# A change to a kernel

A Trainium2 kernel in raw Bass. Each change is traced through the code before it is run; then its result is given, and at the end why.

## The inputs

From the reference program:

~~~python
D_MODEL = 1024
BATCH = 1
SEQ = 256
DEPTH = 2
GRID_W = 64
CTX_LEN = 256
N_MIXERS = 4
N_MOD = 9
BLOCK_Q = 128
ROPE_BASE = 10000.0
EPS = 1e-6
NEG_INF = -1e30
D_FF = 2816
GQA_HEADS = 16
GQA_KV_HEADS = 4
GQA_HEAD_DIM = 64
GQA_WINDOW = 128
DIFF_HEADS = 8
DIFF_HEAD_DIM = 64
HGRN_HEADS = 8
HGRN_KEY_DIM = 128
HGRN_VAL_DIM = D_MODEL // HGRN_HEADS
HGRN_CHUNK = 64
MLA_HEADS = 16
MLA_Q_LORA = 256
MLA_KV_LORA = 256
MLA_NOPE = 64
MLA_ROPE = 32
MLA_V_DIM = 64
RET_HEADS = 4
RET_DK = 128
RET_DV = 128
RET_CHUNK = 128
RET_THETA = 10000.0
DIL_HEADS = 8
DIL_DH = 64
DIL_PATTERNS = ((128, 1), (512, 4), (2048, 16))
DIL_BLOCK = 128
ROPE_THETA = 500000.0
ROT_DIM = DIL_DH // 4
GLA_HEADS = 4
GLA_DK = (D_MODEL // 2) // GLA_HEADS
GLA_DV = D_MODEL // GLA_HEADS
GLA_LOWRANK = 16
GLA_TAU = 16.0
GLA_CHUNK = 64
FFN_HIDDEN = 2816
EVEN_IN = sum(EVEN_SIZES)
EVEN_MIX = RET_HEADS * RET_DV + DIL_HEADS * DIL_DH
GLA_IN = sum(GLA_SIZES)
GLA_MIX = GLA_HEADS * GLA_DV
def setup_inputs(seed=0):
    out = dict(first_inputs(seed))
    for name, value in second_inputs(seed + 1).items():
        if name != "x":
            out[name + "_2"] = value
    return out
def setup_inputs(seed=0):
    import zlib
    import numpy as np
    out = dict(_drawn_inputs(seed))
    spreads = {}
    factors = {'gqa_sinks': 8.0, 'diff_subln_w': 2.794, 'gla_b_a_2': 2.782}
    for name, (base, spread) in spreads.items():
        noise = np.random.default_rng([zlib.crc32(name.encode()), seed]).standard_normal(out[name].shape)
        drawn = base * np.exp(spread * noise) if base else spread * noise
        out[name] = jnp.asarray(drawn.astype(out[name].dtype))
    for name, factor in factors.items():
        out[name] = (out[name] * factor).astype(out[name].dtype)
    return out
~~~

## The kernel

This version passes the check below. Parts that the changes do not touch are left out, as marked.

~~~python
import math
from contextlib import ExitStack
import numpy as np
import concourse.bass as bass
from concourse import mybir
F32 = mybir.dt.float32
F32R = mybir.dt.float32r
U32 = mybir.dt.uint32
ACTF = mybir.ActivationFunctionType
ALU = mybir.AluOpType
AX = mybir.AxisListType
P = 128
S = 256
D = 1024
DT = D // P
FF = 2816
FT = FF // P
KH = FT // 2
NMOD = 9
EPS = 1e-6
NEG = -1e30
H_GQA, KV_GQA, HD = 16, 4, 64
H_DIFF = 8
# ... lines 24 to 31 stand in the diff
    for base in range(0, P, period):
        for block in range(0, dim, 2 * half):
            for j in range(half):
                lo, hi = base + block + j, base + block + half + j
# ... lines 36 to 38 left out
def rope_angles(kind):
    pos = np.arange(S, dtype=np.float32)
    if kind == "axial":
        inv = (10000.0 ** (-np.arange(0, 32, 2, dtype=np.float32) / 32)).astype(np.float32)
        row, col = np.floor(pos / 64), pos % 64
        ang = np.concatenate([row[:, None] * inv, row[:, None] * inv, col[:, None] * inv, col[:, None] * inv], -1)
        return np.tile(ang, (1, 2)).T
    if kind == "ret":
# ... lines 47 to 56 left out
    for kind in ("axial", "ret", "dil"):
# ... lines 58 to 84 left out
    c["gla_mask"] = np.tile(inside, (1, 2)).astype(np.uint32)
    return {k: np.ascontiguousarray(v.astype(v.dtype if v.dtype == np.uint32 else np.float32)) for k, v in c.items()}
COLS = {"norm_w": 48, "final_norm_w": 8, "ada_b": 144, "pre2": 16, "mix2": 16, "post2": 16, "final2": 8,
        "subln": 1, "sinks": 16}
# ... lines 89 to 97 stand in the diff
    with ctx:
        def sem(name):
            return ctx.enter_context(nc.semaphore(name))
        def sb(name, shape, dt=F32, stack=ctx):
            return stack.enter_context(nc.sbuf_tensor(name, shape, dt))
        xT = sb("xT", [P, DT, 2 * S])
        XH = sb("XH", [P, DT, 2 * S], F32R)
        XL = sb("XL", [P, DT, 2 * S], F32R)
        raw = sb("raw", [P, 4, KH, P])
        WH = sb("WH", [P, 4, KH, P], F32R)
        WL = sb("WL", [P, 4, KH, P], F32R)
        mods = sb("mods", [P, 2 * ADA_TILES, 2])
        scaleA = sb("scaleA", [P, 2, 3, DT, 2])
        gates = sb("gates", [P, 2, 3, DT, 2])
        halves = sb("halves", [P, 2, DT])
        cols = sb("cols", [P, N_COLS])
        csil = sb("csil", [P, DT, 2])
        ones_d = sb("ones_d", [P, P])
        ones_e = sb("ones_e", [P, P])
        ones_1 = sb("ones_1", [P, P])
        ident = sb("ident", [P, P])
        sq = sb("sq", [P, 2, 2 * S])
# ... lines 120 to 123 left out
        eps = sb("eps", [P, 1])
        token = sb("token", [P, 16])
        def arena(*specs):
            stack = ExitStack()
# ... lines 128 to 134 stand in the diff
        rope_t = lambda n: [(f"{n}_cos", [P, S], F32), (f"{n}_sin", [P, S], F32), (f"{n}_rot", [P, P], F32)]
        (g_proj, g_ks, g_vn, g_o, g_mask, g_swap, g_rt, g_nsink, g_cos, g_sin, g_rot, *g_att) = arena(
            ("g_proj", [P, 12, 2 * S], F32), ("g_ks", [P, 2, 2 * S], F32), ("g_vn", [P, 4, 256], F32),
            ("g_o", [P, 4, 1024], F32), ("g_mask", [P, 2, 512], F32), ("g_swap", [P, P], F32), ("g_rt", [P, 2, S], F32),
            ("g_nsink", [P, 16], F32), *rope_t("g"), *att_tiles("g"))
        (d_q, d_kv, d_vn, d_o, d_ss, d_rt, d_lam, d_lw, d_zero, d_cos, d_sin, d_rot, *d_att) = arena(
# ... lines 141 to 143 left out
        (r_proj, r_vn, r_o, l_o, r_rt, r_mask, r_dmask, r_sm, r_cos, r_sin, r_rot, l_cos, l_sin, l_rot, *l_att) = arena(
# ... lines 145 to 147 left out
        (a_proj, a_vn, a_kn, a_o, a_la, a_zm, a_b, a_el, a_st, a_sm, a_sum, a_mask, a_low, a_w2, a_ba,
         a_wr, a_wh, a_wl) = arena(
# ... lines 150 to 154 left out
            ("a_wr", [P, DT, P], F32), ("a_wh", [P, DT, P], F32R), ("a_wl", [P, DT, P], F32R))
        a_eb = a_zm[:, :, :].rearrange("p a (h n) -> p (a h) n", h=2)
        a_en = a_b
# ... lines 158 to 168 stand in the diff
        piece_done = sem("piece_done")
        act_bank = sem("act_bank")
        dve_bank = sem("dve_bank")
# ... lines 172 to 175 left out
        sq_sum = sem("sq_sum")
# ... lines 177 to 179 left out
        n_low = sem("n_low")
# ... lines 181 to 185 left out
        def rows(w):
            return w.rearrange("(k p) n -> p k n", p=P)
        gemms = []
        state = {"p0": 0, "e0": 0, "r0": 0, "norms": 0, "hid": 0, "split": 0}
        steps = []
        def add(g):
            g.p0, g.e0, g.r0 = state["p0"], state["e0"], state["r0"]
            state["p0"] += 4 * g.iters
            if g.kind == "res":
                state["r0"] += (2 if g.k == KH else 4) * g.iters
            else:
                state["e0"] += g.iters
            gemms.append(g)
            steps.append(("gemm", g))
            return g
        def x_in(k, t):
# ... lines 202 to 204 left out
        def norm(t, weight, shift=None, mode="split"):
            n = dict(i=state["norms"], t=t, weight=weight, shift=shift, mode=mode, h0=state["split"],
                     last=gemms[-1] if gemms and steps[-1][0] != "norm" else None)
            state["norms"] += 1
            state["split"] += DT if mode == "split" else 0
            steps.append(("norm", n))
            return n
        def ada_norm(l, n, t):
            return norm(t, lambda k, half: scaleA[:, l, n, k, half:half + 1],
                        lambda k, half: mods[:, l * ADA_TILES + 3 * n * DT + k, half:half + 1])
# ... lines 215 to 224 stand in the diff
            steps.append(("ffn_end", None))
        def proj(n, w, iters, t, dst, col0=0):
            w = rows(w)
            return add(Gemm("proj", iters, DT, t, lambda i, b: w[:, :, bass.ds(i * 512 + (col0 + P * b), P)],
                            x_in, lambda k: (n_low, n["h0"] + k + 1), dst=dst))
        def out_proj(w, t, ready, gate):
            w = rows(w)
            return add(Gemm("res", 2, DT, t, lambda i, b: w[:, :, bass.ds(i * 512 + P * b, P)],
                            x_in, ready, gate=gate))
        gate1 = lambda l, n: (lambda d, half: gates[:, l, n, bass.ds(d, 1), half:half + 1].rearrange("p o h -> p (o h)"))
        gate2 = lambda n: (lambda d, half: halves[:, n, bass.ds(d, 1)])
        mix_out = [sem(f"mix_out{m}") for m in range(4)]
        dil_out = sem("dil_out")
# ... lines 238 to 256 stand in the diff
            ffn(n, S, gate2(0), A["ffn_pre_w_gate_2"][l], A["ffn_pre_w_up_2"][l], A["ffn_pre_w_down_2"][l])
            n = plain_norm("mix2", l)
            if l == 0:
                mixer(2, n, [(A["ab_w_in_2"][0], 7, S, r_proj, 0)], A["ab_w_out_2"][0], S, gate2(1))
            else:
                mixer(3, n, [(A["gla_w_in_2"][0], 6, S, a_proj, 0)], A["gla_w_out_2"][0], S, gate2(1))
            n = plain_norm("post2", l)
            ffn(n, S, gate2(0), A["ffn_post_w_gate_2"][l], A["ffn_post_w_up_2"][l], A["ffn_post_w_down_2"][l])
        plain_norm("final2", 0, "out")
        following = {id(g): nxt for g, nxt in zip(gemms, gemms[1:] + [None])}
        def res_tile(g, i, b):
            return i * 2 + b // 2 if g.k == KH else i * 4 + b
# ... lines 269 to 304 left out
        class Att:
            def __init__(self, name, jobs, tiles, cols_o, onat, sink=False, x0=0, out=None, squares=None):
                self.jobs, (self.s, self.p, self.pt, self.small) = jobs, tiles
                self.cols, self.sink, self.onat, self.x0, self.squares = cols_o, sink, onat, x0, squares
                self.scores = sem(f"{name}_scores")
                self.max = sem(f"{name}_max")
                self.exp = sem(f"{name}_exp")
                self.norm = sem(f"{name}_norm")
                self.turned = sem(f"{name}_turned")
                self.pt_ready = sem(f"{name}_pt_ready")
                self.o_done = sem(f"{name}_o_done")
                self.o_read = sem(f"{name}_o_read")
                self.o_turned = sem(f"{name}_o_turned")
                self.o_high = sem(f"{name}_o_high")
                self.o_free = out
                self.squared = sem(f"{name}_squared")
# ... lines 321 to 363 left out
        class HeadNorm:
            def __init__(self, name, data, chunks, joined, centre, gate, x0, out, scale=None):
                self.data, self.chunks, self.joined, self.centre = data, chunks, joined, centre
                self.gate, self.x0, self.out, self.scale = gate, x0, out, scale
                self.mean = sem(f"{name}_mean")
                self.centred = sem(f"{name}_centred")
                self.squared = sem(f"{name}_squared")
                self.var = sem(f"{name}_var")
                self.root = sem(f"{name}_root")
                self.gated = sem(f"{name}_gated")
                self.high = sem(f"{name}_high")
                self.sig = sem(f"{name}_sig")
# ... lines 376 to 384 left out
        for kind, what in steps:
            if kind == "gemm":
                seen = what
            if kind == "mix":
                last_proj[what] = seen
# ... lines 390 to 397 left out
            total += 16 * len(consts[m])
            tables_at[m] = total
        turn_before_mix = {0: 2, 1: 5, 2: 8, 3: 11}
# ... lines 401 to 416 stand in the diff
                    for b in range(4):
                        if g.p0 > 0 or not isinstance(i, int):
                            sp.wait_ge(split_done, 4 * it + (b - 3))
                        sp.dma_start(raw[:, b, 0:g.k, :], g.src(i, b)).then_inc(raw_ready[b], 16)
                load(0)
                with sp.Fori(1, g.iters) as i:
                    load(i)
        @block.gpsimd
        def _(pool):
            pool.dma_start(cols[:, :], A["cols"]).then_inc(in_loaded, 16)
# ... lines 427 to 433 stand in the diff
                        pool.wait_ge(gs["zero"], 1)
                        pool.dma_start(a_wr[:, :, 0:GLA_R], rows(A["gla_w_in_2"][0])[:, :, 3072:3072 + GLA_R]).then_inc(tables, 16)
                    else:
# ... lines 437 to 461 stand in the diff
                down = g.k == KH
                if g.kind == "res":
                    out = bank[4 + (b // 2 if down else b % 2)]
                    if not down or a == 0:
                        r = g.r0 + (2 * i + b // 2 if down else 4 * i + b)
                        pe.wait_ge(res_done, r + 1)
                else:
                    out = bank[b]
                    pe.wait_ge(dve_bank if a else act_bank, 2 * (g.e0 + i) + (1 + b // 2))
                for k in range(g.k):
                    kk = k + (KH * a if down else 0)
                    if first and (b < 2 if down else b == 0):
                        pe.wait_ge(*g.ready(kk))
                    high, low = g.rhs(kk, g.t)
                    start = k == 0 and (a == 0 or not down)
                    stop = k == g.k - 1 and (a == 1 or not down)
                    o = out[:, 0:g.t]
                    nc.tensor.matmul(o, WH[:, b, k, :], high, start=start, stop=False)
                    nc.tensor.matmul(o, WH[:, b, k, :], low, start=False, stop=False)
                    last = nc.tensor.matmul(o, WL[:, b, k, :], high, start=False, stop=stop)
                last.then_inc(piece_done, 1)
# ... lines 483 to 489 stand in the diff
                for k in range(DT):
                    pe.wait_ge(sq_ready, DT * n["i"] + k + 1)
                    nc.tensor.matmul(bank[6][:, 0:n["t"]], ones_d[:, :], sq[:, k % 2, 0:n["t"]], start=(k == 0),
                                     stop=(k == DT - 1)).then_inc(sq_sum, 1)
            def banks_free(g):
                pe.wait_ge(act_bank, 2 * (g.e0 + g.iters) + 2)
                pe.wait_ge(dve_bank, 2 * (g.e0 + g.iters) + 2)
                pe.wait_ge(res_done, g.r0 + 2)
            def rotate(m):
                for n, (src, tile, rot, _, _) in enumerate(ropes[m]):
                    if n >= 4:
                        pe.wait_ge(rot_read[m], n - 3)
                    nc.tensor.matmul(bank[n % 4][:, 0:S], rot[:, :], src[:, tile, 0:S], start=True,
# ... lines 503 to 582 left out
            def mix1():
# ... lines 584 to 593 left out
                for h in range(H_DIFF):
                    pe.wait_ge(dif_scaled, 1 + h // 4)
                    for t in range(2):
                        c0 = (h % 2) * S + t * P
# ... lines 598 to 624 left out
            def mix3():
# ... lines 626 to 639 left out
                for h in range(H_GLA):
                    for t in range(2):
                        c0 = (h % 2) * S + t * P
# ... lines 643 to 652 left out
                for h in range(H_GLA):
# ... lines 654 to 673 left out
                    for e in range(2):
# ... lines 675 to 678 left out
                        for n in range(1, 4):
                            c0 = e * 256 + n * 64
                            last = nc.tensor.matmul(o[:, c0:c0 + 64], a_st[:, h % 2, n - 1, e * P:(e + 1) * P],
# ... lines 682 to 686 left out
            for kind, what in steps:
                if kind == "gemm":
                    gemm(what)
                elif kind == "norm":
                    norm_sums(what)
                elif kind == "mix":
                    mixes[what]()
        @block.scalar
        def _(act):
            count = [0]
            def link(ins):
                count[0] += 1
# ... lines 699 to 704 stand in the diff
                act.wait_ge(raw_ready[b], (g.p0 // 4 + i) * 16 + 16)
                if g.p0 > 0 or not isinstance(i, int):
                    act.wait_ge(piece_done, q - 3)
# ... lines 708 to 710 left out
            def body(g, i, ahead):
                q = g.p0 + 4 * i
                t = g.t
                for b in range(4):
                    if g.kind == "up" and b % 2 == 0:
                        act.wait_ge(piece_done, q + (b + 1))
                        nc.scalar.activation(sg[:, b // 2, 0:t], bank[b][:, 0:t], ACTF.Silu).then_inc(act_bank, 1)
                    if g.kind == "proj" and b % 2 == 0:
                        act.wait_ge(piece_done, q + (b + 1))
                        nc.scalar.activation(g.dst[:, bass.ds(i * 4 + b, 1), 0:t], bank[b][:, 0:t].rearrange("p (o n) -> p o n", o=1),
                                             ACTF.Copy).then_inc(act_bank, 1)
                    if g.kind == "up" and b == 2:
                        hidden(g, i, 0)
                    if ahead:
                        high(*ahead, b)
                    if g.kind == "up" and b == 3:
                        hidden(g, i, 1)
            def hidden(g, i, half):
                f = 2 * i + half
                act.wait_ge(dve_bank, 2 * (g.e0 + i) + (3 + half))
                nc.scalar.activation(HH[:, bass.ds(f, 1), 0:g.t], hf[:, half:half + 1, 0:g.t], ACTF.Copy).then_inc(hid_high, 1)
            def gemm(g):
# ... lines 733 to 738 left out
                nxt = following[id(g)]
                body(g, g.iters - 1, (nxt, 0) if nxt else None)
            def norm_act(n):
                t = n["t"]
                for k in range(DT):
                    if n["last"]:
                        act.wait_ge(res_done, x_ready(n, k))
                    if k == 0 and not n["last"] and n["i"] > 0:
                        act.wait_ge(n_mul, DT * n["i"])
                    if k >= 2 or n["i"] > 0:
                        act.wait_ge(sq_sum, DT * n["i"] + k - 1)
                    nc.scalar.activation(sq[:, k % 2, 0:t], xT[:, k, 0:t], ACTF.Square).then_inc(sq_ready, 1)
                act.wait_ge(sq_sum, DT * n["i"] + DT)
                nc.scalar.activation(rstd[:, 0:t], bank[6][:, 0:t], ACTF.Sqrt, bias=eps[:, 0:1]).then_inc(n_root, 1)
                if n["mode"] != "split":
                    return
                for k in range(DT):
                    act.wait_ge(n_mul, DT * n["i"] + k + 1)
# ... lines 757 to 763 left out
            def store_v(m):
                for n, (_, dst) in enumerate(v_groups(m)):
                    act.wait_ge(v_turned[m], n + 1)
                    nc.scalar.activation(dst, bank[6 + n % 2][:, :].rearrange("p (g n) -> p g n", g=4), ACTF.Copy).then_inc(v_stored[m], 1)
            def attention(a):
                jobs, n = a.jobs, len(a.jobs)
                for s in range(n + 6):
# ... lines 771 to 792 left out
                    if a.squares is None and s >= 6 and jobs[s - 6]["last"]:
                        o = jobs[s - 6]["o"]
                        act.wait_ge(a.o_turned, o + 1)
                        nc.scalar.activation(XH[:, a.x0 + o, 0:a.cols], bank[1 + 2 * (o % 2)][:, 0:a.cols], ACTF.Copy).then_inc(a.o_high, 1)
            def head_norm(h):
                for c in range(h.chunks):
                    d = h.data[:, 2 * c:2 * c + 2, :]
                    dst = sq[:, c % 2, :].rearrange("p (e n) -> p e n", e=2)
# ... lines 801 to 804 left out
                    nc.scalar.activation(dst, d, ACTF.Square).then_inc(h.squared, 1)
                    if h.gate:
                        src, t0 = h.gate
                        if c >= 2:
                            act.wait_ge(h.gated, c - 1)
                        nc.scalar.activation(sg[:, c % 2, :].rearrange("p (e n) -> p e n", e=2),
                                             src[:, t0 + 2 * c:t0 + 2 * c + 2, :], ACTF.Silu).then_inc(h.sig, 1)
                    act.wait_ge(h.var, c + 1)
                    nc.scalar.activation(tn[:, c % 2, :].rearrange("p (e n) -> p e n", e=2), stat_of(h, 2 + c % 2), ACTF.Sqrt,
                                         bias=eps[:, 0:1]).then_inc(h.root, 1)
# ... lines 815 to 817 left out
            def mix0():
                act.wait_ge(act_bank, 2 * (last_proj[0].e0 + last_proj[0].iters) + 2)
# ... lines 820 to 824 left out
            def mix1():
# ... lines 826 to 830 left out
                nc.scalar.activation(d_ss[:, :], d_ss[:, :], ACTF.Sqrt, scale=1.0 / P, bias=eps[:, 0:1]).then_inc(dif_root, 1)
# ... lines 832 to 842 left out
            def mix3():
# ... lines 844 to 848 left out
                nc.scalar.activation(a_la[:, :, :], a_la[:, :, :], ACTF.Ln, bias=ones_1[:, 0:1]).then_inc(gs["ln"], 1)
# ... lines 850 to 865 left out
            for kind, what in steps:
                if kind == "gemm":
                    gemm(what)
                elif kind == "norm":
                    norm_act(what)
# ... lines 871 to 877 stand in the diff
            act.wait_ge(out_done, 16)
        @block.vector
        def _(dve):
            count = [0]
            def link(ins):
                count[0] += 1
                ins.then_inc(dve_self, 1)
                dve.wait_ge(dve_self, count[0])
            turns = [0]
            def release():
                turns[0] += 1
                nc.vector.memset(token[:, turns[0]:turns[0] + 1], 0.0).then_inc(arena_free, 1)
# ... lines 890 to 896 stand in the diff
            def low(g, i, b):
# ... lines 898 to 923 stand in the diff
            def body(g, i, ahead):
                q, t = g.p0 + 4 * i, g.t
                down = g.k == KH
                for b in range(4):
                    if g.kind == "up":
                        half = b // 2
                        if b % 2:
                            dve.wait_ge(piece_done, q + (b + 1))
                            dve.wait_ge(act_bank, 2 * (g.e0 + i) + (3 + half))
                            dve.wait_ge(hid_low, 2 * i + (g.hid0 + half + 1))
                            nc.vector.tensor_tensor(hf[:, half, 0:t], sg[:, half, 0:t], bank[b][:, 0:t], ALU.mult).then_inc(dve_bank, 1)
                    if g.kind == "proj" and b % 2:
                        dve.wait_ge(piece_done, q + (b + 1))
                        nc.vector.tensor_copy(g.dst[:, bass.ds(i * 4 + b, 1), 0:t],
                                              bank[b][:, 0:t].rearrange("p (o n) -> p o n", o=1)).then_inc(dve_bank, 1)
                    if g.kind == "res" and (b % 2 or not down):
                        dve.wait_ge(piece_done, q + (b + 1))
                        d = res_tile(g, i, b)
                        src = bank[4 + (b // 2 if down else b % 2)]
                        for half in range(t // S):
                            cs = slice(half * S, half * S + S)
                            x = xT[:, bass.ds(d, 1), cs]
                            last = nc.vector.scalar_tensor_tensor(
                                out=x, in0=src[:, cs].rearrange("p (o n) -> p o n", o=1), scalar=g.gate(d, half), in1=x,
                                op0=ALU.mult, op1=ALU.add)
                        last.then_inc(res_done, 1)
                    if g.kind == "up" and b == 2:
                        hidden_low(g, i, 0)
                    if ahead:
                        low(*ahead, b)
                    if g.kind == "up" and b == 3:
                        hidden_low(g, i, 1)
            def hidden_low(g, i, half):
                f = 2 * i + half
                dve.wait_ge(hid_high, g.hid0 + f + 1)
# ... lines 959 to 968 stand in the diff
                link(nc.vector.reciprocal(rstd[:, 0:t], rstd[:, 0:t]))
                def scaled(k):
                    if n["mode"] == "split" and k >= 2:
                        dve.wait_ge(n_low, n["h0"] + k - 1)
                    for half in range(t // S):
                        cs = slice(half * S, half * S + S)
                        dst = tn[:, k % 2, cs] if n["mode"] == "split" else xT[:, k, cs]
                        last = nc.vector.scalar_tensor_tensor(out=dst, in0=xT[:, k, cs], scalar=n["weight"](k, half),
                                                              in1=rstd[:, cs], op0=ALU.mult, op1=ALU.mult)
                    last.then_inc(n_mul, 1)
                def rest(k):
                    dve.wait_ge(n_high, n["h0"] + k + 1)
                    if n["shift"]:
                        for half in range(t // S):
                            cs = slice(half * S, half * S + S)
                            last = nc.vector.scalar_tensor_tensor(
                                out=XL[:, k, cs], in0=tn[:, k % 2, cs], scalar=n["shift"](k, half),
                                in1=XH[:, k, cs].bitcast(F32), op0=ALU.add, op1=ALU.subtract)
                    else:
                        last = nc.vector.tensor_tensor(XL[:, k, 0:t], tn[:, k % 2, 0:t], XH[:, k, 0:t].bitcast(F32), ALU.subtract)
                    last.then_inc(n_low, 1)
# ... lines 990 to 998 left out
            def rotate(m):
                tmp = rope_tmp[m]
                dve.wait_ge(tables, tables_at[m])
                for n, (src, tile, _, cos, sin) in enumerate(ropes[m]):
# ... lines 1003 to 1006 left out
                    nc.vector.tensor_tensor(tmp[:, n % 2, :], bank[n % 4][:, 0:S], sin[:, :], ALU.mult).then_inc(rot_read[m], 1)
                    link(nc.vector.tensor_tensor(x, x, cos[:, :], ALU.mult))
                    nc.vector.tensor_tensor(x, x, tmp[:, n % 2, :], ALU.add).then_inc(roped[m], 1)
            def attention(a):
                jobs, n = a.jobs, len(a.jobs)
                for s in range(n + 7):
                    if 1 <= s <= n:
# ... lines 1014 to 1019 left out
                        else:
# ... lines 1021 to 1024 left out
                            nc.vector.scalar_tensor_tensor(out=a.p[:, (s - 1) % 2, 0:nk], in0=a.logits(s - 1, 1), scalar=sm[:, 5:6],
                                                           in1=a.logits(s - 1, 0), op0=ALU.mult, op1=ALU.add).then_inc(a.norm, 1)
                    if 4 <= s < n + 4:
# ... lines 1028 to 1030 left out
                        nc.vector.tensor_scalar(a.onat[:, j["t"], j["c0"]:j["c0"] + j["width"]], bank[6 + (s - 4) % 2][:, 0:j["width"]],
                                                sm[:, 6:7], None, ALU.mult).then_inc(a.o_read, 1)
                    if s < n:
# ... lines 1034 to 1039 left out
                        for m in range(nm):
# ... lines 1041 to 1044 left out
                            if a.sink:
                                nc.vector.tensor_scalar(sm[:, 0:1], sm[:, 6:7], -HD ** -0.5, g_nsink[:, j["head"]:j["head"] + 1],
                                                        ALU.mult, ALU.min).then_inc(a.max, 1)
                            else:
                                nc.vector.tensor_scalar(sm[:, m:m + 1], sm[:, 6 + m:7 + m], -HD ** -0.5, None, ALU.mult).then_inc(a.max, 1)
                    if a.squares is None and s >= 7 and jobs[s - 7]["last"]:
                        o = jobs[s - 7]["o"]
                        dve.wait_ge(a.o_high, o + 1)
                        nc.vector.tensor_tensor(XL[:, a.x0 + o, 0:a.cols], bank[1 + 2 * (o % 2)][:, 0:a.cols],
                                                XH[:, a.x0 + o, 0:a.cols].bitcast(F32), ALU.subtract).then_inc(a.o_free, 1)
            def head_norm(h):
                for c in range(h.chunks):
# ... lines 1057 to 1063 left out
                    if h.gate:
                        link(nc.vector.tensor_tensor(d, d, r, ALU.mult))
                        dve.wait_ge(h.sig, c + 1)
                        nc.vector.tensor_tensor(d, d, sg[:, c % 2, :].rearrange("p (e n) -> p e n", e=2), ALU.mult).then_inc(h.gated, 1)
                    else:
                        nc.vector.scalar_tensor_tensor(out=d, in0=d, scalar=h.scale[:, 0:1], in1=r, op0=ALU.mult,
                                                       op1=ALU.mult).then_inc(h.gated, 1)
# ... lines 1071 to 1078 left out
            def mix1():
                dve.wait_ge(tables, tables_at[1])
                lp = d_lam[:, :].rearrange("p (a b) -> p a b", b=2)
                nc.vector.tensor_tensor(d_lw[0:64, 8:10], lp[:, :, 0], lp[:, :, 1], ALU.mult).then_inc(lam_prod, 1)
# ... lines 1083 to 1092 left out
                for half in range(2):
                    o = d_o[:, :, half * 512:half * 512 + 512].rearrange("p t (h n) -> p t h n", h=4)
                    inv = d_ss[:, :].rearrange("p (t h o) -> p t h o", t=2, o=1)[:, :, 4 * half:4 * half + 4, :]
                    nc.vector.tensor_tensor(o, o, inv.to_broadcast([P, 2, 4, P]), ALU.mult).then_inc(dif_scaled, 1)
                for i in range(4):
                    dve.wait_ge(dif_high, i + 1)
                    nc.vector.scalar_tensor_tensor(
                        out=XL[:, 2 * i:2 * i + 2, 0:S], in0=bank[i][:, :].rearrange("p (e n) -> p e n", e=2), scalar=d_lw[:, 0:1],
                        in1=XH[:, 2 * i:2 * i + 2, 0:S].bitcast(F32), op0=ALU.mult, op1=ALU.subtract).then_inc(mix_out[1], 2)
            def mix2():
                rotate(2)
                for h in range(H_RET):
# ... lines 1105 to 1107 left out
                    nc.vector.tensor_tensor(r_sm[:, h % 2, :], bank[h % 2][:, 0:384], r_mask[:, h, :], ALU.mult).then_inc(ret_masked, 1)
                head_norm(hn[2])
                attention(dil)
            def mix3():
# ... lines 1112 to 1130 left out
                nc.vector.tensor_tensor(e3, b3[:, :, GLA_C - 1:GLA_C].to_broadcast([P, 16, GLA_C]), b3, ALU.subtract).then_inc(gs["bd"], 1)
                q, k = a_proj[:, 0:4, :], a_proj[:, 4:8, :]
                dve.wait_ge(gs["eb"], 1)
                nc.vector.scalar_tensor_tensor(out=q, in0=q, scalar=P ** -0.5, in1=a_eb[:, :, :], op0=ALU.mult, op1=ALU.mult).then_inc(gs["qt"], 1)
                dve.wait_ge(gs["el"], 1)
                nc.vector.tensor_tensor(a_el[:, :, :], k, a_el[:, :, :], ALU.mult).then_inc(gs["ko"], 1)
                dve.wait_ge(gs["eb"], 2)
                dve.wait_ge(gs["ko"], 1)
                nc.vector.tensor_tensor(k, k, a_en[:, :, :], ALU.mult).then_inc(gs["kt"], 1)
                for h in range(H_GLA):
# ... lines 1141 to 1144 left out
                    for n in range(3):
# ... lines 1146 to 1148 left out
                        else:
                            dve.wait_ge(gs["st"], 3 * h + n)
                            c0 = n * GLA_C + GLA_C - 1
                            nc.vector.scalar_tensor_tensor(out=a_st[:, h % 2, n, :], in0=a_st[:, h % 2, n - 1, :],
                                                           scalar=a_eb[:, h, c0:c0 + 1], in1=bank[2 + n][:, 0:256],
                                                           op0=ALU.mult, op1=ALU.add).then_inc(gs["st"], 1)
                head_norm(hn[3])
            mixes = [mix0, mix1, mix2, mix3]
            for kind, what in steps:
                if kind == "gemm":
                    if what.kind == "proj" and what is last_proj[3]:
                        nc.vector.memset(a_wr[:, :, :], 0.0).then_inc(gs["zero"], 1)
                    gemm(what)
                elif kind == "norm":
                    norm_dve(what)
# ... lines 1164 to 1170 stand in the diff
          "ffn_post_w_gate_2", "ffn_post_w_up_2", "ffn_post_w_down_2"]
def kernel(**inputs):
    import concourse.bacc as bacc
    from concourse.bass_utils import run_bass_kernel_spmd as run
    def col(a):
# ... lines 1176 to 1178 left out
    packed = {"norm_w": col(inputs["norm_w"]), "final_norm_w": col(inputs["final_norm_w"]), "ada_b": col(inputs["ada_b"]),
              "pre2": col(inputs["ffn_pre_norm_2"]), "mix2": col(inputs["mix_norm_2"]), "post2": col(inputs["ffn_post_norm_2"]),
              "final2": col(inputs["final_norm_2"]), "subln": col(inputs["diff_subln_w"]),
              "sinks": np.broadcast_to(np.asarray(inputs["gqa_sinks"]).reshape(1, -1), (P, H_GQA))}
    arrays["cols"] = np.ascontiguousarray(np.concatenate([packed[n] for n in COLS], 1))
    arrays["c_cols"] = np.ascontiguousarray(np.stack([col(inputs["c"]), col(inputs["c_ctx"])], 2))
# ... lines 1185 to 1189 left out
    A = {n: nc.dram_tensor(f"in_{n}", a.shape, mybir.dt.from_np(a.dtype), kind="ExternalInput").ap() for n, a in arrays.items()}
    A["out"] = nc.dram_tensor("out_T", (D, S), F32, kind="ExternalOutput").ap()
    build(nc, A)
    r = run(nc, [{f"in_{n}": a for n, a in arrays.items()}], core_ids=[0])
    return np.ascontiguousarray(r.results[0]["out_T"].T).reshape(1, S, D)
~~~

## The check

Each version is built for the chip and then run in the instruction-level simulator with its race detector on. The run must end, and the outputs must be finite and agree with the reference within bounds. A version can fail by a data race, a semaphore race, a deadlock, NaN or inf, wrong values, a read of memory that it has not written, or a refusal by the build. The simulator fills memory that was never written with NaN and refuses most reads of bytes that still belong to an earlier tile. The race detector takes semaphore waits and drains, with what follows from them, as order. Queue order serves between TensorE's matmuls and transposes, except in the row-tile case below; on another engine it does not order a compute instruction's write after an earlier compute instruction's read, whatever the distance. It also counts as data races, when nothing orders them, two engines on one PSUM bank and 32-partition quadrant, reads included; two matmuls from different row tiles of one tiling mode into one bank and quadrant; and two Pool instructions in which different Q7 cores both read or both write the same 16 partitions, the cores being counted from each operand's start partition. A wait on an engine's compute instruction covers its earlier compute instructions. Most reads of SBUF or PSUM bytes last written under another tensor's name are refused, padding included.

## Change 1, to the kernel above

~~~diff
--- before.py
+++ after.py
@@ -24,8 +24,7 @@
 LAMBDA_INIT = 0.8 - 0.6 * math.exp(-0.3 * 1)
 H_RET, H_DIL = 4, 8
 H_GLA, GLA_DV, GLA_C, GLA_R = 4, 256, 64, 16
-ADA_SLOTS = 6
-ADA_UNITS = 2 * NMOD * D // 256
+ADA_FIRST = 20
 ADA_TILES = NMOD * DT
 def rope_rotation(dim, half, period):
     r = np.zeros((P, P), np.float32)
@@ -89,9 +88,11 @@
 COL_AT = dict(zip(COLS, np.cumsum([0] + list(COLS.values()))[:-1].tolist()))
 N_COLS = sum(COLS.values())
 class Gemm:
-    def __init__(self, kind, iters, k, t, src, rhs, ready, dst=None, gate=None, hid0=0):
+    def __init__(self, kind, iters, k, t, src, rhs, ready, dst=None, gate=None, hid0=0, ada=None):
         self.kind, self.iters, self.k, self.t, self.src, self.rhs, self.ready = kind, iters, k, t, src, rhs, ready
         self.dst, self.gate, self.hid0 = dst, gate, hid0
+        self.norm_sums = 0
+        self.ada = ada
         self.p0 = self.e0 = self.r0 = 0
 def build(nc, A):
     ctx = ExitStack()
@@ -128,7 +129,8 @@
             got = [sb(n, s, d, stack) for n, s, d in specs]
             stack.close()
             return got
-        (ada_ring,) = arena(("ada_ring", [P, ADA_SLOTS, DT, 256], F32))
+        (ada_first,) = arena(("ada_first", [P, ADA_FIRST // 2, DT, 256], F32))
+        ada_slot = sq[:, :, :].rearrange("p a (k n) -> p (a k) n", n=P)
         HH, HL = arena(("HH", [P, FT, 2 * S], F32R), ("HL", [P, FT, 2 * S], F32R))
         att_tiles = lambda n: [(f"{n}_s", [P, 4, 512], F32), (f"{n}_p", [P, 2, 512], F32),
                                (f"{n}_pt", [P, 2, 512], F32), (f"{n}_small", [P, 64, 8], F32)]
@@ -158,11 +160,11 @@
         bank = [ctx.enter_context(nc.psum_tensor(f"bank{i}", [P, 512], F32)) for i in range(8)]
         in_loaded = sem("in_loaded")
         raw_ready = [sem(f"raw_ready{b}") for b in range(4)]
-        ada_ready = [sem(f"ada_ready{n}") for n in range(ADA_SLOTS)]
+        ada_first_ready = [sem(f"ada_first{n}") for n in range(ADA_FIRST // 2)]
+        ada_ready = sem("ada_ready")
         ada_used = sem("ada_used")
         ada_out = sem("ada_out")
         csil_ready = sem("csil_ready")
-        mods_ready = sem("mods_ready")
         setup_done = sem("setup_done")
         h_done = sem("h_done")
         split_done = sem("split_done")
@@ -215,10 +217,12 @@
         def plain_norm(name, l, mode="split"):
             at = COL_AT[name] + DT * l
             return norm(S, lambda k, half: cols[:, at + k:at + k + 1], None, mode)
-        def ffn(n, t, gate, wg, wu, wd):
+        def ffn(n, t, gate, wg, wu, wd, ada=None):
             wg, wu, wd = rows(wg), rows(wu), rows(wd)
+            first_sums = DT * (n["i"] + 1)
             up = add(Gemm("up", KH, DT, t, lambda i, b: (wg, wu)[b % 2][:, :, bass.ds(i * 256 + b // 2 * P, P)],
-                          x_in, lambda k: (n_low, n["h0"] + k + 1), hid0=state["hid"]))
+                          x_in, lambda k: (n_low, n["h0"] + k + 1), hid0=state["hid"], ada=ada))
+            up.norm_sums = first_sums
             add(Gemm("res", 4, KH, t, lambda i, b: wd[:, KH * (b % 2):KH * (b % 2) + KH, bass.ds(i * 256 + b // 2 * P, P)],
                      hid_in, lambda k: (hid_low, up.hid0 + k + 3), gate=gate))
             state["hid"] += FT
@@ -238,19 +242,20 @@
         mix_ready = [lambda k: (mix_out[0], k + 1), lambda k: (mix_out[1], k + 1),
                      lambda k: (mix_out[2], k + 1) if k < 4 else (dil_out, k - 3), lambda k: (mix_out[3], k + 1)]
         def mixer(m, n, projs, w_out, t, gate):
+            steps.append(("mix_start", m))
             for w, iters, tt, dst, col0 in projs:
                 proj(n, w, iters, tt, dst, col0)
             steps.append(("mix", m))
             out_proj(w_out, t, mix_ready[m], gate)
         for l in range(2):
-            ffn(ada_norm(l, 0, 2 * S), 2 * S, gate1(l, 0), A["ffn_w_gate"][l, 0], A["ffn_w_up"][l, 0], A["ffn_w_down"][l, 0])
+            ffn(ada_norm(l, 0, 2 * S), 2 * S, gate1(l, 0), A["ffn_w_gate"][l, 0], A["ffn_w_up"][l, 0], A["ffn_w_down"][l, 0], ada=(ADA_FIRST, ADA_FIRST + 8 * KH)[l])
             if l == 0:
                 mixer(0, ada_norm(0, 1, 2 * S), [(A["gqa_w_in"][0], 3, 2 * S, g_proj, 0)], A["gqa_w_out"][0], 2 * S, gate1(0, 1))
             else:
                 mixer(1, ada_norm(1, 1, 2 * S), [(A["diff_w_in"][0], 2, S, d_q, 0), (A["diff_w_in"][0], 4, 2 * S, d_kv, 1024)],
                       A["diff_w_out"][0], S, gate1(1, 1))
             t = 2 * S if l == 0 else S
-            ffn(ada_norm(l, 2, t), t, gate1(l, 2), A["ffn_w_gate"][l, 1], A["ffn_w_up"][l, 1], A["ffn_w_down"][l, 1])
+            ffn(ada_norm(l, 2, t), t, gate1(l, 2), A["ffn_w_gate"][l, 1], A["ffn_w_up"][l, 1], A["ffn_w_down"][l, 1], ada=(ADA_FIRST + 4 * KH, None)[l])
         plain_norm("final_norm_w", 0, "replace")
         for l in range(2):
             n = plain_norm("pre2", l)
@@ -401,16 +406,9 @@
         block = ctx.enter_context(nc.Block())
         @block.sync
         def _(sp):
-            ada = A["ada_w"].rearrange("l (k p) n -> p l k n", p=P)
-            for l in range(2):
-                def load_ada(i, first):
-                    for s in range(ADA_SLOTS):
-                        if not first:
-                            sp.wait_ge(ada_used, i * ADA_SLOTS + (l * ADA_UNITS // 2 - ADA_SLOTS + s + 1))
-                        sp.dma_start(ada_ring[:, s], ada[:, l, :, bass.ds(i * (256 * ADA_SLOTS) + 256 * s, 256)]).then_inc(ada_ready[s], 16)
-                load_ada(0, l == 0)
-                with sp.Fori(1, ADA_UNITS // 2 // ADA_SLOTS) as i:
-                    load_ada(i, False)
+            ada = rows(A["ada_w"][0])
+            for u in range(ADA_FIRST // 2):
+                sp.dma_start(ada_first[:, u], ada[:, :, u * 256:(u + 1) * 256]).then_inc(ada_first_ready[u], 16)
             for g in gemms:
                 def load(i):
                     it = g.p0 // 4 + i
@@ -427,7 +425,22 @@
             pool.dma_start(csil[:, :, :], A["c_cols"]).then_inc(in_loaded, 16)
             pool.dma_start(ident[:, :], A["ident"]).then_inc(in_loaded, 16)
             pool.dma_start(xT[:, :, :], A["xT"].rearrange("(k p) n -> p k n", p=P)).then_inc(in_loaded, 16)
-            for m in range(4):
+            def stream_ada(g):
+                pool.wait_ge(sq_sum, g.norm_sums)
+                def load(tile, layer, col):
+                    pool.wait_ge(ada_used, tile)
+                    pool.dma_start(ada_slot[:, :, :], rows(A["ada_w"][layer])[:, :, bass.ds(col, P)]).then_inc(ada_ready, 16)
+                tiles = min(4 * g.iters, 2 * ADA_TILES - g.ada)
+                if g.ada < ADA_TILES < g.ada + tiles:
+                    with pool.Fori(g.ada, ADA_TILES) as n:
+                        load(n, 0, n * P)
+                    with pool.Fori(ADA_TILES, g.ada + tiles) as n:
+                        load(n, 1, n * P - ADA_TILES * P)
+                else:
+                    layer = g.ada // ADA_TILES
+                    with pool.Fori(g.ada, g.ada + tiles) as n:
+                        load(n, layer, n * P - layer * ADA_TILES * P)
+            def load_tables(m):
                 pool.wait_ge(arena_free, turn_before_mix[m])
                 for dst, name in consts[m]:
                     if name is None:
@@ -437,25 +450,33 @@
                         src = A[name]
                         d = dst[tuple([slice(None)] * len(dst.shape))]
                         pool.dma_start(d, src).then_inc(tables, 16)
+            for kind, what in steps:
+                if kind == "gemm" and what.ada is not None:
+                    stream_ada(what)
+                if kind == "mix_start":
+                    load_tables(what)
             pool.wait_ge(tables, tables_at[3])
         @block.tensor
         def _(pe):
             pe.wait_ge(csil_ready, 1)
-            def ada_turn(i, first):
-                for u in range(ADA_SLOTS):
-                    pe.wait_ge(ada_ready[u], 16 * i + 16)
-                    if u % 3 == 0 and not first:
-                        pe.wait_ge(ada_out, 2 * i + (u // 3 - 1))
-                    for half in range(2):
-                        c0 = 2 * (2 * (u % 3) + half)
-                        for k in range(DT):
-                            last = nc.tensor.matmul(bank[6 + u // 3][:, c0:c0 + 2], ada_ring[:, u, k, half * P:(half + 1) * P],
-                                                    csil[:, k, :], start=(k == 0), stop=(k == DT - 1))
-                    last.then_inc(ada_used, 1)
-            ada_turn(0, True)
-            with pe.Fori(1, ADA_UNITS // ADA_SLOTS) as i:
-                ada_turn(i, False)
-            pe.wait_ge(ada_out, ADA_UNITS // 3)
+            pe.wait_ge(setup_done, 1)
+            for u in range(ADA_FIRST // 2):
+                pe.wait_ge(ada_first_ready[u], 16)
+                for half in range(2):
+                    c0 = 2 * (2 * u + half)
+                    for k in range(DT):
+                        last = nc.tensor.matmul(bank[7][:, c0:c0 + 2], ada_first[:, u, k, half * P:(half + 1) * P],
+                                                csil[:, k, :], start=(k == 0), stop=(k == DT - 1))
+            last.then_inc(ada_used, ADA_FIRST)
+            def ada_piece(g, i, b):
+                n = 4 * i + (g.ada + b)
+                pe.wait_ge(ada_ready, n * 16 - 16 * (ADA_FIRST - 1))
+                if b == 0:
+                    pe.wait_ge(ada_out, i + g.ada // 4)
+                for k in range(DT):
+                    last = nc.tensor.matmul(bank[7][:, 2 * b:2 * b + 2], ada_slot[:, k, :], csil[:, k, :],
+                                            start=(k == 0), stop=(k == DT - 1))
+                last.then_inc(ada_used, 1)
             def piece(g, i, b, first):
                 a = b % 2
                 pe.wait_ge(split_done, g.p0 + 4 * i + (b + 1))
@@ -483,7 +504,15 @@
             def gemm(g):
                 for b in range(4):
                     piece(g, 0, b, True)
-                with pe.Fori(1, g.iters) as i:
+                    if g.ada is not None:
+                        ada_piece(g, 0, b)
+                whole = g.iters if g.ada is None else min(g.iters, (2 * ADA_TILES - g.ada) // 4)
+                with pe.Fori(1, whole) as i:
+                    for b in range(4):
+                        piece(g, i, b, False)
+                        if g.ada is not None:
+                            ada_piece(g, i, b)
+                for i in range(whole, g.iters):
                     for b in range(4):
                         piece(g, i, b, False)
             def norm_sums(n):
@@ -699,6 +728,7 @@
                 ins.then_inc(act_self, 1)
                 act.wait_ge(act_self, count[0])
             act.wait_ge(in_loaded, 64)
+            act.wait_ge(setup_done, 1)
             nc.scalar.activation(csil[:, :, :], csil[:, :, :], ACTF.Silu).then_inc(csil_ready, 1)
             def high(g, i, b):
                 q = g.p0 + 4 * i + b
@@ -871,7 +901,7 @@
                 elif kind == "mix":
                     mixes[what]()
                     turn[0] += 1
-                else:
+                elif kind == "ffn_end":
                     turn[0] += 1
             act.wait_ge(n_mul, DT * state["norms"])
             act.dma_start(A["out"].rearrange("(k p) n -> p k n", p=P), xT[:, :, 0:S]).then_inc(out_done, 16)
@@ -890,7 +920,7 @@
             nc.vector.memset(ones_d[:, :], 1.0 / D)
             nc.vector.memset(ones_1[:, :], 1.0)
             nc.vector.memset(eps[:, :], EPS).then_inc(hid_low, 2)
-            nc.vector.memset(ones_e[:, :], 1.0 / P)
+            nc.vector.memset(ones_e[:, :], 1.0 / P).then_inc(setup_done, 1)
             nc.vector.memset(halves[:, 0, :], 0.5).then_inc(dve_bank, 2)
             nc.vector.memset(halves[:, 1, :], 1.0).then_inc(res_done, 2)
             nc.vector.memset(token[:, 0:1], 0.0).then_inc(act_bank, 2)
@@ -898,26 +928,28 @@
                 dve.wait_ge(h_done, g.p0 + 4 * i + (b + 1))
                 nc.vector.tensor_tensor(WL[:, b, 0:g.k, :], raw[:, b, 0:g.k, :], WH[:, b, 0:g.k, :].bitcast(F32),
                                         ALU.subtract).then_inc(split_done, 1)
+            ab = COL_AT["ada_b"]
+            def ada_store(tile0, tiles):
+                bias = cols[:, bass.ds(tile0 + ab, tiles)].rearrange("p (n o) -> p n o", o=1).to_broadcast([P, tiles, 2])
+                nc.vector.tensor_tensor(mods[:, bass.ds(tile0, tiles), :], bank[7][:, 0:2 * tiles].rearrange("p (n o) -> p n o", o=2),
+                                        bias, ALU.add).then_inc(ada_out, tiles // 4)
+            def derive(t0, t1):
+                dve.wait_ge(ada_out, t1 // 4)
+                for l in range(2):
+                    for n in range(3):
+                        m0 = l * ADA_TILES + 3 * n * DT
+                        if t0 < m0 + 2 * DT <= t1:
+                            w0 = COL_AT["norm_w"] + (3 * l + n) * DT
+                            w = cols[:, w0:w0 + DT].rearrange("p (n o) -> p n o", o=1).to_broadcast([P, DT, 2])
+                            link(nc.vector.scalar_tensor_tensor(out=scaleA[:, l, n], in0=mods[:, m0 + DT:m0 + 2 * DT, :], scalar=1.0,
+                                                                in1=w, op0=ALU.add, op1=ALU.mult))
+                        if t0 < m0 + 3 * DT <= t1:
+                            link(nc.vector.tensor_scalar(gates[:, l, n], mods[:, m0 + 2 * DT:m0 + 3 * DT, :],
+                                                         1.0 if n == 1 else 0.5, None, ALU.mult))
             dve.wait_ge(in_loaded, 64)
-            ab = COL_AT["ada_b"]
-            with dve.Fori(0, ADA_UNITS // ADA_SLOTS) as i:
-                for half in range(2):
-                    dve.wait_ge(ada_used, i * ADA_SLOTS + 3 * half + 3)
-                    bias = cols[:, bass.ds(i * 12 + (ab + 6 * half), 6)].rearrange("p (n o) -> p n o", o=1).to_broadcast([P, 6, 2])
-                    nc.vector.tensor_tensor(mods[:, bass.ds(i * 12 + 6 * half, 6), :],
-                                            bank[6 + half][:, 0:12].rearrange("p (n o) -> p n o", o=2), bias, ALU.add).then_inc(ada_out, 1)
-            dve.wait_ge(ada_out, ADA_UNITS // 3)
-            for l in range(2):
-                for n in range(3):
-                    m0 = l * ADA_TILES + 3 * n * DT
-                    w0 = COL_AT["norm_w"] + (3 * l + n) * DT
-                    w = cols[:, w0:w0 + DT].rearrange("p (n o) -> p n o", o=1).to_broadcast([P, DT, 2])
-                    nc.vector.scalar_tensor_tensor(out=scaleA[:, l, n], in0=mods[:, m0 + DT:m0 + 2 * DT, :], scalar=1.0, in1=w,
-                                                   op0=ALU.add, op1=ALU.mult)
-                    last = nc.vector.tensor_scalar(gates[:, l, n], mods[:, m0 + 2 * DT:m0 + 3 * DT, :], 1.0 if n == 1 else 0.5,
-                                                   None, ALU.mult)
-            last.then_inc(mods_ready, 1)
-            dve.wait_ge(mods_ready, 1)
+            dve.wait_ge(ada_used, ADA_FIRST)
+            ada_store(0, ADA_FIRST)
+            derive(0, ADA_FIRST)
             release()
             for b in range(4):
                 low(gemms[0], 0, b)
@@ -959,10 +991,23 @@
                 nc.vector.tensor_tensor(HL[:, bass.ds(f, 1), 0:g.t], hf[:, half:half + 1, 0:g.t],
                                         HH[:, bass.ds(f, 1), 0:g.t].bitcast(F32), ALU.subtract).then_inc(hid_low, 1)
             def gemm(g):
-                with dve.Fori(0, g.iters - 1) as i:
+                nxt = following[id(g)]
+                if g.ada is None:
+                    with dve.Fori(0, g.iters - 1) as i:
+                        body(g, i, (g, i + 1))
+                    body(g, g.iters - 1, (nxt, 0) if nxt else None)
+                    return
+                def store(i):
+                    dve.wait_ge(ada_used, 4 * i + (g.ada + 4))
+                    ada_store(i * 4 + g.ada, 4)
+                whole = min(g.iters, (2 * ADA_TILES - g.ada) // 4)
+                with dve.Fori(0, min(whole, g.iters - 1)) as i:
                     body(g, i, (g, i + 1))
-                nxt = following[id(g)]
-                body(g, g.iters - 1, (nxt, 0) if nxt else None)
+                    store(i)
+                body(g, g.iters - 1, (nxt, 0))
+                if whole == g.iters:
+                    store(g.iters - 1)
+                derive(g.ada, g.ada + 4 * whole)
             def norm_dve(n):
                 t, i0 = n["t"], DT * n["i"]
                 dve.wait_ge(n_root, n["i"] + 1)
@@ -1164,7 +1209,7 @@
                 elif kind == "mix":
                     mixes[what]()
                     release()
-                else:
+                elif kind == "ffn_end":
                     release()
 _FIXED = ["ffn_w_gate", "ffn_w_up", "ffn_w_down", "gqa_w_in", "gqa_w_out", "diff_w_in", "diff_w_out", "ada_w",
           "ffn_pre_w_gate_2", "ffn_pre_w_up_2", "ffn_pre_w_down_2", "ab_w_in_2", "ab_w_out_2", "gla_w_in_2", "gla_w_out_2",
~~~

### Trace

**1. The diff, hunk by hunk.**
- Constants: `ADA_FIRST = 20` replaces slots and units.
- `Gemm` gains `norm_sums` and `ada`.
- Arena: `ada_first` [P,10,8,256] replaces a six-slot ring; `ada_slot` is a view of `sq`.
- Semaphores: `ada_first_ready[10]`, one `ada_ready`; `mods_ready` goes.
- `ffn`: `ada` and `first_sums` are put on the "up" gemm. Its starts are 20, 64 and 108.
- `mixer` adds a `mix_start` step.
- Sync: ten first loads, then the weights.
- Pool: `stream_ada` into `sq`, and `load_tables` by step.
- TensorE: 20 tiles into bank 7, then `ada_piece` between pieces, with the loop split at `whole`.
- ScalarE: waits on `setup_done`; `ffn_end` is tested by name.
- VectorE: `setup_done`, `ada_store`, `derive`, and a new `gemm` with stores.

**2. Space and view.** `ada_first` takes 10*8*256*4 = 81920 bytes per partition. `HH` and `HL` take 2*22*512*4 = 90112 in the same arena, so the arena's largest member does not grow. `sq` has 2*512 = 1024 elements, and `(a k) n` with n=128 gives 8x128, one weight tile. This closes.

**3. First turn.** Ten units of two halves write bank 7 columns 0..39. Each group finishes before the next opens, so a later `start` clearing the bank's bits destroys no sum. `last.then_inc(ada_used, ADA_FIRST)` gives 20. VectorE waits for 20, stores 20 tiles and adds 20//4 = 5 to `ada_out`; `derive(0, 20)` waits for 5. It forms the scale of layer 0, n=0, since 0 < 16 <= 20. The gate ends at 24 and is left for later. The first norm reads shift tiles 0..7 and scale tiles 8..15, both present.

**4. Are all later modulations there in time?** The first "up" covers 20..63. `derive(20, 64)` gives gate n=0 (24), scale and gate n=1 (40, 48), and scale n=2 (64). The second covers 64..107: gate n=2 (72), layer 1 n=0 (88, 96). The third covers 108..143: n=1 (112, 120) and n=2 (136, 144). Each norm or down projection comes after its derive, and `link` orders the derived values. The second stream splits at 72 with columns `n * P - ADA_TILES * P`, starting at 0 of layer 1. This closes.

**5. The single slot.** Pool waits `ada_used >= n` before tile n. At n=20 TensorE waits `20*16 - 304 = 16`; at n=21 it waits for 32. Only one of these DMAs is in flight, so increments of two cannot mix. The full 16 per tile is what the Trainium skill's page on DMA, "Bandwidth & Descriptors", says is needed for all data to have landed.

Could the DMA overwrite squares still being summed? `pool.wait_ge(sq_sum, g.norm_sums)` asks for DT*(n+1), every sum of that norm. Could the next norm's `Square` overwrite a tile still being read? ScalarE waits on `res_done` from down-projection pieces, and the TensorE instructions behind those come after the ada matmuls. This closes.

**6. Bank 7.** TensorE at b=0 of trip i waits `ada_out >= i + g.ada//4`: 5 at the first trip of the first gemm, and 6 at trip 1, after `store(0)`. `store(i)` waits for `ada_used >= 4i + g.ada + 4`, all four tiles. Bank 6 keeps the norm sums. A mixer's bank 7 use follows `res_done` waits, which come later in VectorE's queue than the stores. No overlap appears.

**7. Pool's order.** Releases count: ada 1, ffn 2, mix0 3, ffn 4, ffn 5, mix1 6. `turn_before_mix` of 2 and 5 is met before mix0 and mix1. `stream_ada` for the next gemm starts after the table loads. There is no cycle here.

**8. VectorE `gemm`, first two streams.** For ada=20, `whole = min(11, 124//4=31) = 11`. `Fori(0, min(11, 10))` runs bodies 0..9 with stores, then body 10 and `store(10)`. `ada_out` is 5+11 = 16 = 64//4. For ada=64, `whole = min(11, 20) = 11`, with the same shape; `ada_out` is 27 = 108//4. Both close.

**9. VectorE `gemm`, third stream (ada=108).** `whole = min(11, 36//4) = 9`. `Fori(0, min(9, 10))` runs i = 0..8. The next printed line is `body(g, g.iters - 1, (nxt, 0))`, which is body 10. Does anything run body 9? TensorE has the extra loop `for i in range(whole, g.iters)` and so runs pieces 9 and 10. VectorE has only the Fori and the last body. Body 9 never runs on VectorE.

**10. What that leaves undone.** Let p be this gemm's `p0` and e its `e0`.
- Body 8 did `low(g, 9, b)`, so `split_done` is p+40. `low(g, 10, b)` belonged to body 9 and is absent.
- `dve_bank` stands at 2(e+9)+2, counting the initial 2.
- VectorE goes to body 10, where b=0 calls `low(nxt, 0, 0)`. That waits `h_done >= nxt.p0 + 1`, which is p+45.
- ScalarE in body 9 performs `high(g,10,0)` and `high(g,10,1)` at most, so `h_done` is at most p+42. At b=2 it calls `hidden(g, 9, 0)`, which waits `dve_bank >= 2(e+9)+3`. Only the missing multiply of body 9 would give that.
- TensorE finishes pieces of trip 9, then piece (10, 0) waits `split_done >= p+41`, while the count is p+40.

Could any other increment help? `h_done` needs ScalarE, ScalarE needs VectorE's `dve_bank`, and VectorE sits on `h_done`. The printed `body` and `hidden` fix this cycle on every schedule. `store(8)` itself only needs `ada_used` 144, which TensorE reaches in trip 8, so VectorE does arrive at body 10.

**11. Remaining places.** `setup_done` is incremented after `ones_d`, `ones_1` and `eps`, so its waiters see them. The unknown `mix_start` kind is skipped by the `elif` chains, and the `ffn_end` tests keep the turn counts right. Had the missing body not blocked, two hidden tiles would also have been absent, but the stall comes first.

**12. Weighing.** The slot, bank 7, arena and derive order all hold. The dropped trip 9 in layer 1's first "up" gemm is certain and makes three engines wait on each other for ever. The forecast is a deadlock.

Verdict before the run: it deadlocks (chance of passing: 3 in 100).

### Result

The version deadlocked.

~~~text
DeadlockException: Deadlock detected!
simulate(): machine quiescent with 6 timeline(s) still parked — deadlock:
  Core 0: DVE waits for ACT, ACT waits for DVE.
  The program has branches, so an instruction said to be still to come may never run.
  Core 0: DVE is stuck at I-14895 (TensorTensor, kernel.py:929): h_done (Sem120) is 182 and must be >= 185. ACT I-11260 (Activation, kernel.py:738) adds 1 on each pass of its loop, and ACT is stuck in that loop at I-17543; 147 more instructions would add to it.
  Core 0: ACT is stuck at I-17543 (FusedRegOps, just before kernel.py:761): dve_bank (Sem124) is 70 and must be >= 71. DVE I-14899 (TensorTensor, kernel.py:966) would add 1, but comes 2 instructions after I-14895, where DVE is stuck; 37 more instructions would add to it.
  Core 0: PE is stuck at I-4516 (EventSemaphore, just before kernel.py:500): split_done (Sem121) is 180 and must be >= 181. DVE I-14895 (TensorTensor, kernel.py:929) would add 1, but DVE is stuck at it; 143 more instructions would add to it.
  Core 0: SP is stuck at I-356 (DMACopy, kernel.py:418): split_done (Sem121) is 180 and must be >= 181. DVE I-14895 (TensorTensor, kernel.py:929) would add 1, but DVE is stuck at it; 143 more instructions would add to it.
  Core 0: PL is stuck at I-1181 (DMACopy, kernel.py:452): arena_free (Sem137) is 4 and must be >= 5. DVE I-15032 (Memset, kernel.py:919) would add 1, but comes 46 instructions after I-14895, where DVE is stuck; 8 more instructions would add to it.
~~~

## Trying a fix

Steps 9 and 10 found this fault. With p0 140 and e0 25, `h_done` 182 against 185, `dve_bank` 70 against 71 and `split_done` 180 against 181 all point to VectorE's missing body 9. The repair must run VectorE's trips from `whole` to `g.iters - 2` without stores.

~~~diff
--- before.py
+++ after.py
@@ -1005,4 +1005,6 @@
                     body(g, i, (g, i + 1))
                     store(i)
+                for i in range(whole, g.iters - 1):
+                    body(g, i, (g, i + 1))
                 body(g, g.iters - 1, (nxt, 0))
                 if whole == g.iters:
~~~

For the third stream the new loop runs trip 9 alone: it supplies the split of trip 10 and two multiplies, so `dve_bank` and `split_done` advance. For the first two streams `range(11, 10)` is empty. `ada_out` still ends at 36, as `derive` asks. The counts close; what remains is a race or value fault that the deadlock hid, and the orders around `sq` and bank 7 make that unlikely. Chance of passing: 88 in 100.

The patched version passed the check.

The pass confirms the forecast: the trip that step 9 found missing now runs, and no hidden race or wrong value shows in the simulator; the patched version was not run on a chip. The patch cures the fault and gives up no part of the change. It acts only in the stream that starts at 108; the printed tail on TensorE already covers its own trips, so no other place needs mending.

## Why change 1 failed

The rule comes from the code: where engines share a gemm's counters, each must run the body once for each of the gemm's trips, whether or not a store goes with it. Before the change, VectorE's `with dve.Fori(0, g.iters - 1) as i:` and its last body covered all 11. The modulation tiles may limit the stores, not the bodies. The waits of the failing version would hang a chip as well (not run).

The trace in hindsight. The forecast of a deadlock was right. Step 9 decided it, and the counts of step 10 match the message.

Step 10 is false in "Only the missing multiply of body 9 would give that": body 10's multiply, I-14899, would also add 1, but it comes 2 instructions after the stuck I-14895. Step 12 is false in "three engines wait on each other": the cycle has two, DVE and ACT; PE waits on DVE, and neither waits on PE.

The patched version keeps the shared `sq` slot, the bank 7 stores and the derive order, and its pass settles those doubts for the simulator only.

To carry over. When a change shortens a loop on one engine because side work runs out early, add up the trips of loop and tail on every engine that shares its semaphores, using the case where the side work ends first (here 9 of 11).
